# A change to a kernel

A Trainium2 kernel in Tile for eight cores. Each change is traced through the code before it is run; then its result is given, and at the end why.

## The inputs

From the reference program:

~~~python
D_MODEL = 1024
BATCH = 1
SEQ = 1024
DEPTH = 1
D_SSM = D_MODEL // 2
SSM_GROUP = 16
N_SSM_GROUPS = D_SSM // SSM_GROUP
SSM_STATE = 64
HEAD_DIM = 64
D_ATTN = D_MODEL - D_SSM
N_HEADS = D_ATTN // HEAD_DIM
N_KV_HEADS = 2
GQA = N_HEADS // N_KV_HEADS
D_KV = N_KV_HEADS * HEAD_DIM
D_IN = D_SSM + D_ATTN + 6 * D_KV + 3 * N_HEADS
CMP_BLOCK = 32
CMP_STRIDE = 16
SEL_BLOCK = 64
SEL_TOPK = 16
N_LOCAL_BLOCKS = 2
WINDOW = 512
Q_BLOCK = 128
N_BUCKETS = 32
MAX_DISTANCE = 128
N_GROUPS = 4
EXPERTS_PER_GROUP = 8
TOPK_EXPERT = 2
D_EXPERT = D_MODEL // 4
EPS = 1e-6
NEG = -1e30
BIG = 1e9
kernel_name = 'hymba_s5_nsa_hier_moe_block'
~~~

The reference program's inputs, by name, type and shape, before any split over the cores:

~~~text
x: bfloat16 [1, 1024, 1024]
norm1_g: bfloat16 [1, 1024]
norm2_g: bfloat16 [1, 1024]
final_g: bfloat16 [1024]
w_in: bfloat16 [1, 1024, 1816]
w_out: bfloat16 [1, 1024, 1024]
ssm_a_re: bfloat16 [1, 32, 64]
ssm_a_im: bfloat16 [1, 32, 64]
ssm_b_re: bfloat16 [1, 32, 64, 16]
ssm_b_im: bfloat16 [1, 32, 64, 16]
ssm_c_re: bfloat16 [1, 32, 16, 64]
ssm_c_im: bfloat16 [1, 32, 16, 64]
ssm_d: bfloat16 [1, 32, 16]
ssm_log_dt: bfloat16 [1, 32]
ssm_w_glu: bfloat16 [1, 512, 1024]
cmp_pos: bfloat16 [1, 2, 32, 64]
cmp_w1: bfloat16 [1, 2, 32, 64, 64]
cmp_w2: bfloat16 [1, 2, 64, 64]
rel_bias: bfloat16 [32, 8]
router_g_w: bfloat16 [1, 1024, 4]
router_g_b: bfloat16 [1, 4]
router_e_w: bfloat16 [1, 4, 1024, 8]
router_e_b: bfloat16 [1, 4, 8]
exp_w_gate: bfloat16 [1, 4, 8, 1024, 256]
exp_w_up: bfloat16 [1, 4, 8, 1024, 256]
exp_w_down: bfloat16 [1, 4, 8, 256, 1024]
~~~

## The kernel

This version passes the check below. Parts that the changes do not touch are left out, as marked.

~~~python
import itertools
import math
import numpy as np
import ml_dtypes
import concourse.bass as bass
import concourse.tile as tile
from concourse import mybir
F32 = mybir.dt.float32
BF = mybir.dt.bfloat16
FP16 = mybir.dt.float16
I32 = mybir.dt.int32
U32 = mybir.dt.uint32
ALU = mybir.AluOpType
ACT = mybir.ActivationFunctionType
AX = mybir.AxisListType
FILL = (0, 0, 1, 1, 0, 0, 1, 1, 1, 1, 1, 1, 1, 1, 1, 1, 0)
GROUPS = [list(range(8))]
CORES = ("core_a", "core_b", "hbm")
NEG = 1.0e30
CAP = 48
SHARE = {name: names[0] for names in (
    ("w_in", "eg"), ("skv", "ed"), ("wout", "every"), ("w1", "oneh"), ("sq", "sq2", "sq3"),
    ("xg", "x2"), ("sF", "x2g"), ("sqq", "h2_hl"), ("rqq", "x1"), ("qT", "h2_T"),
    ("sph", "sys", "y1_hl", "eyo0"), ("srn", "sg_x", "y1_T", "eyo1"), ("sE", "yg_hl", "exg0"), ("sft", "yg_T", "exg1"),
    ("sT", "yat_hl", "exg2"), ("sET", "cmo", "yat_T", "exg3"), ("sug", "sgl", "yk0"), ("sU", "hb", "yk1"), ("sW", "sg_y", "ra", "fin"),
    ("sR", "cT"), ("sX", "ce"),
    ("xh", "zt"), ("kvT0", "eyo2"), ("kvT1", "eyo3"), ("su", "y1"), ("xl", "g2"), ("u", "gf"),
) for name in names}
GC = math.sqrt(2.0 / math.pi)
def input_shard_spec():
    return {
        "x": (None, CORES, None),
        "ssm_a_re": (None, CORES, None),
        "ssm_a_im": (None, CORES, None),
        "ssm_b_re": (None, CORES, None, None),
        "ssm_b_im": (None, CORES, None, None),
        "ssm_c_re": (None, CORES, None, None),
        "ssm_c_im": (None, CORES, None, None),
        "ssm_d": (None, CORES, None),
        "ssm_log_dt": (None, CORES),
        "rel_bias": (None, CORES),
        "exp_w_gate": (None, ("core_a", "core_b"), "hbm", None, None),
        "exp_w_up": (None, ("core_a", "core_b"), "hbm", None, None),
        "exp_w_down": (None, ("core_a", "core_b"), "hbm", None, None),
    }
def _bucket(n):
    n = np.maximum(n, 0)
    nf = np.maximum(n, 1).astype(np.float32)
    large = 16 + (np.log(nf / 16) / math.log(8.0) * 16).astype(np.int32)
    return np.where(n < 16, n, np.minimum(large, 31))
def _constants():
    c = {}
    b16 = ml_dtypes.bfloat16
    eye = np.eye(128, dtype=np.float32)
    c["eye_b"] = eye.astype(b16)
    c["eye_h"] = eye.astype(np.float16)
    c["eye_f"] = np.concatenate([eye, np.zeros((128, 128), np.float32)], 1)
    c["shift_b"] = np.concatenate([eye, np.zeros((128, 128), np.float32)], 1).astype(b16)
    c["rev_b"] = eye[::-1].copy().astype(b16)
    rev119 = np.zeros((128, 128), np.float32)
    rev119[:119, :119] = np.eye(119)[::-1]
    c["rev119_b"] = rev119.astype(b16)
    k = np.arange(128)
    c["tri_b"] = (k[:, None] < k[None, :]).astype(b16)
    c["wmask_b"] = np.where(k[None, :] <= k[:, None], NEG, 0.0).astype(b16)
    d = np.arange(128)
    oh = np.zeros((32, 128), np.float32)
    oh[_bucket(d), d] += 1.0
    oh[31, :] -= 1.0
    c["oh_b"] = np.concatenate([-oh, -oh[:, ::-1]], 1).astype(b16)
    base = np.where(np.arange(2048) < 1023, NEG, 0.0).astype(np.float32)
    base = np.concatenate([base, np.where(np.arange(512) >= 256, NEG, 0.0).astype(np.float32)])
    c["base_f"] = base[None, :]
    jj = np.concatenate([np.arange(7, -1, -1), np.arange(1, 9)]).astype(np.float32)
    row = np.concatenate([jj, np.arange(128), np.arange(128)]).astype(np.float32)
    c["ramp_f"] = np.broadcast_to(row[None], (128, row.size)).copy()
    sel = np.zeros((16, 128), np.float32)
    sel[np.arange(16), 112 + np.arange(16)] = 1.0
    c["seld_f"] = np.concatenate([sel, np.eye(16, dtype=np.float32)], 1)
    small = np.zeros((128, 128), np.float32)
    small[:, 0:32] = np.arange(32)[None]
    e = np.arange(32)
    small[:, 32:64] = ((e % 4 // 2 * 8 + e // 4) * CAP)[None]
    small[:, 74] = 0.0
    small[:, 75] = 4096.0
    small[:, 64:72] = np.arange(8)[None]
    small[:, 72] = (np.arange(128) >= 31)
    small[:, 73] = np.arange(128)
    c["small_f"] = small
    vals = np.zeros((128, 2, 8, 4, 2), np.float32)
    vals[:, 0, :, :, 0] = np.arange(128)[:, None, None]
    vals[:, 1, :, :, 0] = (np.arange(8) * 128)[None, :, None]
    vals[:, 1, :, :, 1] = (np.arange(8) * CAP)[None, :, None] - 4096
    c["vals_b"] = vals.reshape(128, 128).astype(b16)
    c["iota_b"] = np.broadcast_to(np.arange(128)[None], (128, 128)).astype(b16).copy()
    return c
def _pack(names, c, dtype):
    where, parts, at = {}, [], 0
    for n in names:
        a = c[n]
        full = np.zeros((128, a.shape[1]), a.dtype)
        full[:a.shape[0]] = a
        where[n] = (at, at + a.shape[1])
        at += a.shape[1]
        parts.append(full)
    return np.concatenate(parts, 1).astype(dtype), where
def kernel(tc, ins, outs):
    _Kernel(tc, ins, outs).run()
class _Kernel:
    dbg = None
    def __init__(self, tc, ins, outs):
        self.tc, self.nc, self.ins, self.outs = tc, tc.nc, ins, outs
    def t(self, name, shape, dt=F32, **kw):
        if name in SHARE:
            kw["tag"] = SHARE[name]
        return self.sb.tile(shape, dt, name=name, **kw)
    def dump(self, name, ap):
        if self.dbg is not None:
            self.dbg(self.nc, name, ap)
    def tt(self, eng, out, a, b, op):
        return eng.tensor_tensor(out=out, in0=a, in1=b, op=op)
    def stt(self, out, a, s, b, op0, op1, **kw):
        return self.nc.vector.scalar_tensor_tensor(out=out, in0=a, scalar=s, in1=b, op0=op0, op1=op1, **kw)
    def a2a(self, out_ap, in_ap, shared, **kw):
        tc = self.tc
        with tc.collective(replica_groups=GROUPS, shared_outs=[shared], sems=1) as cc:
            inc = cc.remote_dma_broadcast_einops(out_ap, in_ap, remote_sem=cc.sems[0], **kw)
            cc.wait_inc(cc.sems[0], inc, acquire=[shared])
    def rsqrt_mean(self, out, ssq):
        nc = self.nc
        v = self.t(f"rs{self.uid()}", [128, 1])
        nc.vector.tensor_scalar(out=v[:], in0=ssq, scalar1=1.0 / 1024, scalar2=1e-6, op0=ALU.mult, op1=ALU.add)
        nc.gpsimd.tensor_tensor(out=out, in0=v[:], in1=self.mhalf[:], op=ALU.pow)
    _n = 0
    def uid(self):
        _Kernel._n += 1
        return _Kernel._n
    def run(self):
        tc = self.tc
        with tc.sbuf_pool(name="sb", bufs=1) as sb, tc.psum_pool(name="ps", bufs=1) as ps:
            self.sb, self.ps = sb, ps
            self.load()
            with tc.manual_schedule(engines={mybir.EngineType.PE}):
                self.project_in()
                self.tables()
                self.project()
                side = itertools.chain(self.ssm_prep(), self.ssm(), self.compress(), self.compressed(), self.glu())
                next(side)
                next(side)
                self.turn(side)
                self.attention(side)
                self.mix()
                self.route()
                self.experts()
                self.finish()
    def ps_s(self, shape=(128, 1024), dt=F32):
        return self.ps.tile(list(shape), dt, name="pss", tag="s", bufs=2)
    def ps_t(self, shape=(128, 8, 128), dt=BF):
        return self.ps.tile(list(shape), dt, name="pst", tag="tp", bufs=2)
    def ps_m(self, shape=(128, 512), dt=F32):
        return self.ps.tile(list(shape), dt, name="psm", tag="m", bufs=1)
    _x = 0
    def ps_x(self, shape=(128, 512), dt=F32):
        self._x += 1
        return (self.ps_m, self.ps_o)[self._x % 2](shape, dt)
    def ps_o(self, shape=(128, 512), dt=F32):
        return self.ps.tile(list(shape), dt, name="pso", tag="o", bufs=1)
    def load(self):
        nc, ins = self.nc, self.ins
        sy, gp = nc.sync, nc.gpsimd
        self.x = self.t("x", [128, 1024], BF)
        sy.dma_start(out=self.x[:], in_=ins["x"][0])
        consts = _constants()
        self.base = consts["base_f"]
        b16 = ml_dtypes.bfloat16
        self.c = {}
        def pack(name, names, np_dt, dt, eng):
            arr, where = _pack(names, consts, np_dt)
            d = nc.inline_tensor(arr, name="cst_" + name)
            tl = self.t("c_" + name, list(arr.shape), dt)
            eng.dma_start(out=tl[:], in_=d[:, :])
            for n, (lo, hi) in where.items():
                self.c[n] = tl[:, lo:hi]
        pack("b0", ("shift_b", "oh_b"), b16, BF, sy)
        self.c["eye_b"] = self.c["shift_b"][:, 0:128]
        g1 = self.t("g1", [128, 8], BF)
        sy.dma_start(out=g1[:], in_=ins["norm1_g"][0].rearrange("(k p) -> p k", p=128))
        self.g1 = g1
        ac = nc.scalar
        self.are = self.t("are", [128, 2], BF)
        self.aim = self.t("aim", [128, 2], BF)
        self.ldt = self.t("ldt", [128, 2], BF)
        for b in range(2):
            ac.dma_start(out=self.ldt[b * 64:(b + 1) * 64, :],
                         in_=ins["ssm_log_dt"][0].rearrange("(a b) -> b a", b=2)[b:b + 1, :].to_broadcast([64, 2]))
        for tl, n in ((self.are, "ssm_a_re"), (self.aim, "ssm_a_im")):
            ac.dma_start(out=tl[:], in_=ins[n][0].rearrange("(a b) p -> (b p) a", b=2))
        pack("f0", ("ramp_f", "seld_f"), np.float32, F32, sy)
        w = self.t("w_in", [128, 8, 1816], BF)
        wsrc = ins["w_in"][0].rearrange("(k p) c -> p k c", p=128)
        sy.dma_start(out=w[:, :, 1024:1536], in_=wsrc[:, :, 1024:1536])
        self.sb_b = self.t("sb_b", [128, 2, 2, 16], BF)
        for i, n in enumerate(("ssm_b_re", "ssm_b_im")):
            sy.dma_start(out=self.sb_b[:, :, i, :], in_=ins[n][0].rearrange("(a b) p h -> (b p) a h", b=2))
        self.sb_c = self.t("sb_c", [16, 2, 4, 64], BF)
        for i, n in enumerate(("ssm_c_re", "ssm_c_im")):
            sy.dma_start(out=self.sb_c[:, i], in_=ins[n][0].rearrange("g h p -> h g p"))
        self.dd = self.t("dd", [16, 4], BF)
# ... lines 209 to 214 left out
        td = nc.dram_tensor("t_dram", [2560], F32)
# ... lines 216 to 236 left out
    def behind(self, inst, first):
        self.tc.add_manual_dep(getattr(inst, "ins", inst), getattr(first, "ins", first).name,
                               mybir.DependencyInfo(mybir.DependencyClass.Sync, mybir.DependencyReason.DATA), reason="late load")
        return inst
    def load_w1(self, first):
        self.w1 = self.t("w1", [128, 32, 2, 64], BF)
        for r in range(2):
            for i in range(2):
                self.behind(self.nc.sync.dma_start(out=self.w1[r * 64:(r + 1) * 64, :, i],
                                                   in_=self.ins["cmp_w1"][0, i].rearrange("l d e -> d l e")), first)
    def load_late(self, first):
        nc, ins = self.nc, self.ins
        sy = nc.sync
        chain = [first, first]
        def ld(out, in_):
            chain.append(self.behind(sy.dma_start(out=out, in_=in_), chain[-2]))
# ... lines 253 to 283 left out
        self.ybuf = [nc.dram_tensor(f"yb_dram{h}", [8 * CAP, 1024], BF) for h in range(2)]
# ... lines 285 to 295 left out
    def project_in(self):
        nc, tc = self.nc, self.tc
        V, S, G, PE = nc.vector, nc.scalar, nc.gpsimd, nc.tensor
# ... lines 299 to 311 left out
        S.copy(out=xh[:], in_=xg[:])
# ... lines 313 to 319 left out
    def project(self):
        nc, tc = self.nc, self.tc
        V, S, G, PE = nc.vector, nc.scalar, nc.gpsimd, nc.tensor
        rstd, xh, xl = self.pj
        def mm(out, lo, n):
            for k in range(8):
                PE.matmul(out, xh[:, k, :], self.w_in[:, k, lo:lo + n], start=k == 0, stop=False)
            for k in range(8):
                PE.matmul(out, xl[:, k, :], self.w_in[:, k, lo:lo + n], start=False, stop=k == 7)
# ... lines 329 to 331 left out
        def spread(z, t0, t1):
            zz = z[:, 0:(t1 - t0) * 128].rearrange("p (t k d) -> p k t d", k=2, d=64)
            for k in range(2):
                S.activation(skv[:, k, 0, t0:t1, 0, :], zz[:, k], ACT.Copy, scale=rstd[:])
                self.stt(skv[:, k, 0, t0:t1, 1, :], zz[:, k], rstd[:], skv[:, k, 0, t0:t1, 0, :], ALU.mult, ALU.subtract)
            n = (t1 - t0) * 128
            src = [skv[:, k, 0, t0:t1].rearrange("p t l d -> p (t l d)").unsqueeze(1) for k in range(2)]
            dst = [skv[:, k, 1:4, t0:t1].rearrange("p j t l d -> p j (t l d)") for k in range(2)]
            V.tensor_copy(out=dst[0], in_=src[0].to_broadcast([128, 3, n]))
            S.copy(out=dst[1][:, 0:1], in_=src[1])
            V.tensor_copy(out=dst[1][:, 1:2], in_=src[1])
            G.tensor_copy(out=dst[1][:, 2:3], in_=src[1])
# ... lines 344 to 361 left out
        S.copy(out=qv[:, :, 3, :], in_=qv[:, :, 2, :])
# ... lines 363 to 370 left out
        ud = nc.dram_tensor("u_dram", [1024, 64], F32)
        pat = "R p S f -> S p R f"
        with tc.collective(replica_groups=GROUPS, shared_outs=[self.rkv[:], self.rqg[:], ud[:, :]], sems=3) as cc:
            n0 = cc.remote_dma_broadcast_einops(self.rkv[:].rearrange("p r t l d -> p r (t l d)"), skv[:].rearrange("p k j t l d -> p (k j) (t l d)"),
                                                remote_sem=cc.sems[0], rearrange=pat)
            n1 = cc.remote_dma_broadcast_einops(self.rqg[:], sq_[:], remote_sem=cc.sems[1], rearrange=pat)
            n2 = cc.remote_dma_broadcast_einops(ud[:, :].rearrange("(r p) f -> r p f", p=128), su[:], remote_sem=cc.sems[2], rearrange="R p S f -> S R p f")
            cc.wait_inc(cc.sems[0], n0, acquire=[self.rkv[:]])
            cc.wait_inc(cc.sems[1], n1, acquire=[self.rqg[:]])
            cc.wait_inc(cc.sems[2], n2, acquire=[ud[:, :]])
        self.rq = self.rqg[:, :, 0:256].rearrange("p r (a d) -> p r a d", a=4)
        self.tt(V, self.rg[:], self.rqg[:, :, 256:260], self.rqg[:, :, 260:264], ALU.add)
# ... lines 383 to 388 left out
    def ssm_prep(self):
        nc = self.nc
        V, S, G, PE = nc.vector, nc.scalar, nc.gpsimd, nc.tensor
# ... lines 392 to 407 left out
        MAGIC = 12582912.0
# ... lines 409 to 416 left out
        L = self.t("sL", [128, 2, 2, 16])
        self.tt(V, L[:], tr[:, :, :, 0:16], mag[:].unsqueeze(2).to_broadcast([128, 2, 2, 16]), mul)
        LI, LR = L[:, :, 0], L[:, :, 1]
# ... lines 420 to 449 left out
        E = self.t("sE", [128, 2, 2, 8, 16])
# ... lines 451 to 468 left out
        C = self.t("sC", [128, 2, 2, 16])
        V.tensor_copy(out=C[:], in_=cps[:])
        CN = self.t("sCN", [128, 2, 16])
        V.tensor_scalar(out=CN[:], in0=C[:, 1], scalar1=-1.0, scalar2=None, op0=mul)
        F = self.t("sF", [128, 2, 2, 2, 8, 16])
        G.memset(F[:], 0.0)
        ft = self.t("sft", [128, 2, 2, 8, 16])
        for a in range(2):
# ... lines 477 to 479 left out
            cn = CN[:, a].unsqueeze(1).to_broadcast(sh)
            for i, (p, r, op) in enumerate(((cr, cn, add), (cn, cr, sub))):
                self.tt(V, ft[:, a, 0], lr, p, mul)
                self.tt(V, ft[:, a, 1], li, r, mul)
# ... lines 484 to 486 left out
        CZ = self.t("sCZ", [128, 2, 2, 2, 16], BF)
# ... lines 488 to 495 left out
        EH = self.t("sEH", [128, 2, 2, 2, 128], BF)
# ... lines 497 to 506 left out
        K = self.t("sK", [128, 3, 64], BF)
# ... lines 508 to 518 left out
        T = self.t("sT", [128, 4, 8, 16])
# ... lines 520 to 525 left out
        ET = self.t("sET", [128, 2, 2, 128])
        V.tensor_copy(out=ET[:], in_=ep[:])
        self.s_state = (tr, mag, F, T, ET)
    def ssm(self):
        nc = self.nc
        V, S, G, PE = nc.vector, nc.scalar, nc.gpsimd, nc.tensor
# ... lines 532 to 539 left out
        U = self.t("sU", [128, 4, 128])
# ... lines 541 to 549 left out
        W = self.t("sW", [128, 2, 2, 128])
        X = self.t("sX", [128, 2, 2, 129])
# ... lines 552 to 559 left out
        R = self.t("sR", [128, 2, 2, 128])
# ... lines 561 to 582 left out
        yd = nc.dram_tensor("y_dram", [128, 512], F32)
        self.a2a(yd[:, :].rearrange("(c t) (r f) -> c t r f", t=8, r=8), ys[:].rearrange("p t g h -> p t (g h)"), yd[:, :],
                 rearrange="R (S c) t f -> S c t R f")
        self.y1 = self.t("y1", [128, 512])
        nc.gpsimd.dma_start(out=self.y1[:], in_=yd[:, :])
    def gelu(self, out, in_, shape, nm):
        S = self.nc.scalar
        a = self.t(nm + "_x", shape)
        b = self.t(nm + "_y", shape)
        S.activation(a[:], in_, ACT.Copy, scale=0.5)
        self.stt(b[:], in_, 0.08943, a[:], ALU.mult, ALU.mult)
        self.stt(b[:], b[:], 1.0, in_, ALU.add, ALU.mult)
        S.activation(b[:], b[:], ACT.Tanh, scale=GC)
        self.stt(out, b[:], 1.0, a[:], ALU.add, ALU.mult)
    def tables(self):
        nc = self.nc
        V, PE = nc.vector, nc.tensor
# ... lines 600 to 604 left out
        td = self.td
        nc.sync.dma_start(out=td[1023:1151].unsqueeze(0), in_=row[:, 0:128])
        nc.sync.dma_start(out=td[2176:2304].unsqueeze(0), in_=row[:, 128:256])
        near = self.t("near", [128, 256])
        far = self.t("farc", [119, 128])
        nc.sync.dma_start(out=near[:], in_=bass.AP(td, 2048, [[1, 128], [1, 256]]))
        nc.sync.dma_start(out=far[:], in_=bass.AP(td, 0, [[16, 119], [1, 128]]))
        self.near = self.t("nearb", [128, 2, 256], BF)
        self.cbias = self.t("cbias", [119, 2, 128], BF)
# ... lines 614 to 616 left out
    def tr8(self, dst, src, eng):
        p = self.ps_t()
        for r in range(8):
            self.nc.tensor.transpose(p[:, r, :], src(r), self.c["eye_b"][:])
        if eng is self.nc.scalar:
            eng.copy(out=dst, in_=p[:].rearrange("p r c -> p (r c)"))
        else:
            eng.tensor_copy(out=dst, in_=p[:].rearrange("p r c -> p (r c)"))
    def turn(self, side):
        nc = self.nc
        V, S = nc.vector, nc.scalar
        self.kvT = [self.t(f"kvT{i}", [128, 1024], BF) for i in range(4)]
        self.ksT, self.kwT = self.kvT[2], self.kvT[3]
        self.qT = self.t("qT", [128, 2, 1024], BF)
        for n, (i, tns) in enumerate(((2, 2), (3, 4))):
            self.tr8(self.kvT[i][:], lambda r: self.rkv[:, r, tns].rearrange("p l d -> p (l d)"), (V, S)[n % 2])
        next(side)
        for i in range(2):
            self.tr8(self.qT[:, i], lambda r: self.rq[:, r, 2 * i:2 * i + 2].rearrange("p l d -> p (l d)"), (V, S)[i])
        next(side)
    def compress(self):
        nc = self.nc
        V, S, G, PE = nc.vector, nc.scalar, nc.gpsimd, nc.tensor
# ... lines 640 to 675 left out
    def scores(self, s, b0, b1, q, keys, more):
        PE = self.nc.tensor
        qs = slice(q * 128, q * 128 + 128)
        PE.matmul(s[:, b0 * 128:b1 * 128], self.qT[:, 0, qs], keys, start=True, stop=False)
        for lo, hi, l, r in more:
            PE.matmul(s[:, lo * 128:hi * 128], l, r, start=False, stop=False)
        PE.matmul(s[:, b0 * 128:b1 * 128], self.qT[:, 1, qs], keys, start=False, stop=True)
    def attention(self, between):
        nc = self.nc
        V, S, G, PE = nc.vector, nc.scalar, nc.gpsimd, nc.tensor
# ... lines 686 to 695 left out
        def first(i):
# ... lines 697 to 711 left out
            m = self.sb.tile([128, 1], F32, name="am", tag="am", bufs=4)
            V.tensor_reduce(out=m[:], in_=s[:, 0:n], axis=AX.X, op=ALU.min)
            pr = self.sb.tile([128, 1024], FP16, name="apr", tag="apr", bufs=3)
            S.activation(pr[:, 0:n], s[:, 0:n], ACT.Exp, bias=m[:], scale=-1.0, accum_out=den[:, q, 1 + br:2 + br])
            st[i] = (pr, k0, nb)
        def second(i):
            pr, k0, nb = st[i]
            pt = self.ps_t(dt=FP16)
            for b in range(nb):
                PE.transpose(pt[:, b, :], pr[:, b * 128:(b + 1) * 128], c["eye_h"][:])
            pT = self.sb.tile([128, 8, 128], FP16, name="apT", tag="apT", bufs=2)
            S.copy(out=pT[:, 0:nb], in_=pt[:, 0:nb])
            st[i] = (pT, k0, nb)
        def third(i):
# ... lines 726 to 735 left out
            w = self.sb.tile([128, 2], F32, name="aw", tag="aw", bufs=3)
# ... lines 737 to 756 left out
    def compressed(self):
        nc = self.nc
        V, S, G, PE = nc.vector, nc.scalar, nc.gpsimd, nc.tensor
# ... lines 760 to 795 left out
    def split_T(self, src, n, nm, strided=False):
        nc = self.nc
        V, S = nc.vector, nc.scalar
        hl = self.t(nm + "_hl", [128, 2, n * 128], BF)
        S.copy(out=hl[:, 0], in_=src)
        self.tt(V, hl[:, 1], src, hl[:, 0], ALU.subtract)
        T = self.t(nm + "_T", [128, 2, n, 128], BF)
# ... lines 803 to 812 left out
    def glu(self):
        nc = self.nc
        V, S, G, PE = nc.vector, nc.scalar, nc.gpsimd, nc.tensor
# ... lines 816 to 829 left out
    def mix(self):
        nc = self.nc
        V, S, G, PE = nc.vector, nc.scalar, nc.gpsimd, nc.tensor
        ygT = self.ygT
        ra = self.t("ra", [128, 8, 64])
        self.a2a(ra[:], self.ya[:], ra[:], rearrange="R p S f -> S p R f")
        acc = [self.ps_m(), self.ps_o()]
        for i, T in enumerate((ygT, None)):
            if i == 1:
                T, _ = self.split_T(ra[:].rearrange("p r f -> p (r f)"), 4, "yat")
# ... lines 840 to 849 left out
        self.hT = self.t("h2_T", [128, 2, 8, 128], BF)
        for n in range(2):
            w = slice(n * 512, n * 512 + 512)
            self.tt(V, self.x1[:, w], acc[n][:], self.x[:, w], ALU.add)
            S.copy(out=hl[:, 0, w], in_=self.x1[:, w])
            self.tt(G, self.hb[:, w], self.x1[:, w], self.g2[:, w], ALU.mult)
            self.tt(V, hl[:, 1, w], self.x1[:, w], hl[:, 0, w], ALU.subtract)
            S.activation(sq[:, w], self.x1[:, w], ACT.Square, accum_out=ssq[:, n:n + 1])
            p = self.ps_t()
            for h in range(2):
                for k in range(4):
                    PE.transpose(p[:, 4 * h + k, :], hl[:, h, n * 512 + k:n * 512 + 512:4], self.c["eye_b"][:])
            for h, eng in ((0, S.copy), (1, V.tensor_copy)):
                eng(out=self.hT[:, h, 4 * n:4 * n + 4], in_=p[:, 4 * h:4 * h + 4])
        self.tt(V, ssq[:, 0:1], ssq[:, 0:1], ssq[:, 1:2], ALU.add)
        self.r2 = self.t("rstd2", [128, 1])
        self.rsqrt_mean(self.r2[:], ssq[:, 0:1])
        self.dump("x1", self.x1[:])
    def route(self):
        nc = self.nc
        V, S, G, PE = nc.vector, nc.scalar, nc.gpsimd, nc.tensor
        c = self.c
        sm = c["small_f"]
        r2 = self.r2
        lp = self.ps_m((128, 40))
        steps = [(h, w, k) for k in range(8) for h, w in ((0, 0), (0, 1), (1, 0))]
        for i, (h, w, k) in enumerate(steps):
            PE.matmul(lp[:], self.hT[:, h, k], self.rw[:, w, k], start=i == 0, stop=i == len(steps) - 1)
        lg = self.t("lg", [128, 40])
        self.stt(lg[:], lp[:], r2[:], self.rb[:], ALU.mult, ALU.add)
        gm = self.t("gm", [128, 8])
        gi = self.t("gi", [128, 8], U32)
        V.max(out=gm[:], in_=lg[:, 0:8])
        V.max_index(out=gi[:], in_max=gm[:], in_values=lg[:, 0:8])
        gid = self.t("gid", [128, 1])
        V.tensor_copy(out=gid[:], in_=gi[:, 0:1])
        pen = self.t("pen", [128, 4])
        V.tensor_scalar(out=pen[:], in0=sm[:, 64:68], scalar1=gid[:], scalar2=-1.0, op0=ALU.is_equal, op1=ALU.add)
        le = self.t("le", [128, 32])
        self.stt(le[:].rearrange("p (o e) -> p o e", o=4), pen[:].unsqueeze(2).to_broadcast([128, 4, 8]), NEG,
                 lg[:, 8:40].rearrange("p (o e) -> p o e", o=4), ALU.mult, ALU.add)
        em = self.t("em", [128, 8])
        ei = self.t("ei", [128, 8], U32)
        V.max(out=em[:], in_=le[:])
        V.max_index(out=ei[:], in_max=em[:], in_values=le[:])
        e2 = self.t("e2", [128, 2])
        V.tensor_copy(out=e2[:], in_=ei[:, 0:2])
        M = self.t("mk", [128, 2, 32], BF)
        for k in range(2):
            V.tensor_scalar(out=M[:, k], in0=sm[:, 0:32], scalar1=e2[:, k:k + 1], scalar2=None, op0=ALU.is_equal)
        pay = self.t("pay", [128, 66], BF)
        self.tt(V, pay[:, 0:32], M[:, 0], M[:, 1], ALU.add)
        rp = self.ps_o((128, 32))
        PE.matmul(rp[:], c["tri_b"][:], pay[:, 0:32], start=True, stop=False)
        PE.matmul(rp[:, 1:32:2], self.ones_b[:], pay[:, 0:32:2], start=False, stop=True)
        V.tensor_copy(out=pay[:, 64:65], in_=r2[:])
        self.tt(V, pay[:, 65:66], r2[:], pay[:, 64:65], ALU.subtract)
        V.tensor_copy(out=pay[:, 32:64], in_=rp[:])
        self.hall = nc.dram_tensor("h_all", [1024, 1024], BF)
        self.pall = self.t("pall", [128, 8, 66], BF)
        with self.tc.collective(replica_groups=GROUPS, shared_outs=[self.hall[:, :], self.pall[:]], sems=2) as cc:
            n0 = cc.remote_dma_broadcast_einops(self.hall[:, :].rearrange("(r p) d -> r p d", p=128), self.hb[:], remote_sem=cc.sems[0], repeat="R p d -> S R p d")
            n1 = cc.remote_dma_broadcast_einops(self.pall[:], pay[:], remote_sem=cc.sems[1], repeat="R p f -> S p R f")
            cc.wait_inc(cc.sems[0], n0, acquire=[self.hall[:, :]])
            cc.wait_inc(cc.sems[1], n1, acquire=[self.pall[:]])
        gx = self.t("gx", [128, 4])
        gd = self.t("gd", [128, 1])
        ngm = self.t("ngm", [128, 1])
        V.tensor_scalar(out=ngm[:], in0=gm[:, 0:1], scalar1=-1.0, scalar2=None, op0=ALU.mult)
        S.activation(gx[:], lg[:, 0:4], ACT.Exp, bias=ngm[:], accum_out=gd[:])
        dl = self.t("dl", [128, 1])
        self.tt(V, dl[:], em[:, 1:2], em[:, 0:1], ALU.subtract)
        S.activation(dl[:], dl[:], ACT.Exp)
        wk = self.t("wk", [128, 2])
        t1 = self.t("wt1", [128, 1])
        V.tensor_scalar(out=t1[:], in0=dl[:], scalar1=1.0, scalar2=gd[:], op0=ALU.add, op1=ALU.mult)
        V.reciprocal(out=wk[:, 0:1], in_=t1[:])
        self.tt(V, wk[:, 1:2], wk[:, 0:1], dl[:], ALU.mult)
        self.wk = wk
        rr = self.t("rr", [128, 2, 32])
        self.tt(V, rr[:, 0], rp[:], sm[:, 32:64], ALU.add)
        self.tt(V, rr[:, 1], rr[:, 0], M[:, 1], ALU.mult)
        self.tt(V, rr[:, 0], rr[:, 0], M[:, 0], ALU.mult)
        rs = self.t("rsum", [128, 2])
        V.tensor_reduce(out=rs[:], in_=rr[:], axis=AX.X, op=ALU.add)
        self.ret = self.t("ret", [128, 2], I32)
        V.tensor_copy(out=self.ret[:], in_=rs[:])
        self.dump("wk", wk[:]); self.dump("e2", e2[:]); self.dump("pay", pay[:])
    def experts(self):
        nc = self.nc
        V, S, G, PE = nc.vector, nc.scalar, nc.gpsimd, nc.tensor
        c = self.c
        pid = V.partition_id()
        me = self.t("me", [128, 2, 8, 4], BF)
        for a in range(2):
            V.tensor_copy(out=me[:, a], in_=self.pall[:, :, bass.ds(pid * 4 + 32 * a, 4)])
        mf = me[:, 0].rearrange("p r i -> p (r i)")
        sp = self.ps_m((128, 32))
        PE.matmul(sp[:], c["tri_b"][:], mf, start=True, stop=False)
        for r in range(1, 8):
            PE.matmul(sp[:, 4 * r:32], self.ones_b[:], mf[:, 0:32 - 4 * r], start=False, stop=r == 7)
        slot = self.t("slot", [128, 32])
        self.stt(slot[:], sp[:], 1.0, mf, ALU.add, ALU.mult)
        V.tensor_scalar(out=slot[:], in0=slot[:], scalar1=-1.0, scalar2=None, op0=ALU.add)
        vv = c["vals_b"].rearrange("p (a r i v) -> p a r i v", a=2, r=8, i=4)
        V.tensor_copy(out=vv[:, 0, :, :, 1], in_=me[:, 1])
        oh = self.t("oneh", [128, 4, 8, 128], BF)
        gx = self.t("gix", [128, 4, 2], U32)
        off = c["small_f"][:, 74:76]
        xgs = []
        for i in range(4):
            for r in range(8):
                V.tensor_scalar(out=oh[:, i, r], in0=c["iota_b"][:], scalar1=slot[:, r * 4 + i:r * 4 + i + 1], scalar2=None, op0=ALU.is_equal)
            ip = self.ps_t((128, 2), F32)
            for r in range(8):
                for a in range(2):
                    PE.matmul(ip[:], oh[:, i, r], vv[:, a, r, i], start=r == 0 and a == 0, stop=r == 7 and a == 1)
            self.tt(V, gx[:, i], ip[:], off, ALU.add)
            xg = self.t(f"exg{i}", [128, 1024], BF)
            G.indirect_dma_start(out=xg[:], out_offset=None, in_=self.hall[:, :],
                                 in_offset=bass.IndirectOffsetOnAxis(ap=gx[:, i, 0:1], axis=0))
            xgs.append(xg)
        rq = self.ps_m((128, 4, 2))
        for i in range(4):
            for r in range(8):
                PE.matmul(rq[:, i], oh[:, i, r], self.pall[:, r, 64:66], start=r == 0, stop=r == 7)
        rn = self.t("ern", [128, 3, 4])
        V.tensor_reduce(out=rn[:, 0], in_=rq[:], axis=AX.X, op=ALU.add)
        V.tensor_scalar(out=rn[:, 1], in0=rn[:, 0], scalar1=0.5, scalar2=None, op0=ALU.mult)
        self.tt(V, rn[:, 2], rn[:, 0], rn[:, 1], ALU.mult)
        rbuf = nc.dram_tensor("rb_dram", [16 * CAP, 1024], BF)
        hds = [None] * 4
        def up(i):
            xt = self.ps_t()
            for k in range(8):
                PE.transpose(xt[:, k, :], xgs[i][:, k * 128:(k + 1) * 128], c["eye_b"][:])
            xT = self.sb.tile([128, 8, 128], BF, name="exT", tag="exT", bufs=2)
            V.tensor_copy(out=xT[:, 0:4], in_=xt[:, 0:4])
            S.copy(out=xT[:, 4:8], in_=xt[:, 4:8])
            hp = self.ps_s((128, 512))
            for k in range(8):
                PE.matmul(hp[:], xT[:, k], self.eg[:, i, k], start=k == 0, stop=k == 7)
            sg = self.sb.tile([128, 256], F32, name="esg", tag="esg", bufs=2)
            S.activation(sg[:], hp[:, 0:256], ACT.Tanh, scale=rn[:, 1, i:i + 1])
            self.stt(sg[:], sg[:], 1.0, hp[:, 0:256], ALU.add, ALU.mult)
            hds[i] = self.sb.tile([128, 256], BF, name="ehd", tag="ehd", bufs=2)
            self.stt(hds[i][:], sg[:], rn[:, 2, i:i + 1], hp[:, 256:512], ALU.mult, ALU.mult)
        def down(i):
            ht = self.ps_t((128, 2, 128))
            for k in range(2):
                PE.transpose(ht[:, k, :], hds[i][:, k * 128:(k + 1) * 128], c["eye_b"][:])
            hT = self.sb.tile([128, 2, 128], BF, name="ehT", tag="ehT", bufs=2)
            V.tensor_copy(out=hT[:], in_=ht[:])
            yo = self.t(f"eyo{i}", [128, 1024], BF)
            for n in range(2):
                yp = (self.ps_m, self.ps_o)[n]()
                w = slice(n * 512, n * 512 + 512)
                for k in range(2):
                    PE.matmul(yp[:], hT[:, k], self.ed[:, i, k, w], start=k == 0, stop=k == 1)
                (V.tensor_copy, S.copy)[n](out=yo[:, w], in_=yp[:])
            ybuf = self.ybuf[i // 2]
            G.indirect_dma_start(out=ybuf[:, :], out_offset=bass.IndirectOffsetOnAxis(ap=gx[:, i, 1:2], axis=0),
                                 in_=yo[:], in_offset=None, bounds_check=8 * CAP - 1, oob_is_err=False)
            if i % 2:
                h = i // 2 * 8 * CAP
                part = rbuf[h:h + 8 * CAP, :]
                self.a2a(part.rearrange("(r c) d -> r c d", r=8), ybuf[:, :].rearrange("(s c) d -> s c d", s=8), part,
                         rearrange="R S c d -> S R c d")
        up(0)
        for i in range(4):
            if i < 3:
                up(i + 1)
            down(i)
        self.yk = []
        for k in range(2):
            y = self.t(f"yk{k}", [128, 1024], BF)
            G.indirect_dma_start(out=y[:], out_offset=None, in_=rbuf[:, :],
                                 in_offset=bass.IndirectOffsetOnAxis(ap=self.ret[:, k:k + 1], axis=0))
            self.yk.append(y)
    def finish(self):
        nc = self.nc
        V, S, G = nc.vector, nc.scalar, nc.gpsimd
        x2 = self.t("x2", [128, 1024])
        xg = self.t("x2g", [128, 1024])
        sq = self.t("sq3", [128, 1024], BF)
        ssq = self.t("ssq3", [128, 2])
        fin = self.t("fin", [128, 1024], BF)
        r = self.t("rstd3", [128, 1])
        halves = [slice(n * 512, n * 512 + 512) for n in range(2)]
        for n, w in enumerate(halves):
            self.stt(x2[:, w], self.yk[0][:, w], self.wk[:, 0:1], self.x1[:, w], ALU.mult, ALU.add)
        for n, w in enumerate(halves):
            self.stt(x2[:, w], self.yk[1][:, w], self.wk[:, 1:2], x2[:, w], ALU.mult, ALU.add)
            S.activation(sq[:, w], x2[:, w], ACT.Square, accum_out=ssq[:, n:n + 1])
            self.tt((G, V)[n], xg[:, w], x2[:, w], self.gf[:, w], ALU.mult)
        self.tt(V, ssq[:, 0:1], ssq[:, 0:1], ssq[:, 1:2], ALU.add)
        self.rsqrt_mean(r[:], ssq[:, 0:1])
        V.tensor_scalar(out=fin[:, halves[1]], in0=xg[:, halves[1]], scalar1=r[:], scalar2=None, op0=ALU.mult)
        S.activation(fin[:, halves[0]], xg[:, halves[0]], ACT.Copy, scale=r[:])
        every = self.t("every", [128, 8, 1024], BF)
        self.a2a(every[:], fin[:], every[:], repeat="R p f -> S p R f")
        nc.sync.dma_start(out=self.outs[0][0].rearrange("(r p) d -> p r d", p=128), in_=every[:])
~~~

## The check

Each version is built for the chip and then run in the instruction-level simulator with its race detector on. The run must end, and the outputs must be finite and agree with the reference within bounds. A version can fail by a data race, a semaphore race, a deadlock, NaN or inf, wrong values, a read of memory that it has not written, or a refusal by the build. The simulator fills memory that was never written with NaN and refuses most reads of bytes that still belong to an earlier tile. Tile gives a tile its slot at its first write; tiles of one tag take their slots in the order in which the code first writes them, while other ready work may be reordered; a deadlock over slots is found when the kernel is built.

## Change 1, to the kernel above

~~~diff
--- before.py
+++ after.py
@@ -5,6 +5,7 @@
 import concourse.bass as bass
 import concourse.tile as tile
 from concourse import mybir
+from concourse.replica_groups import get_cc_xor_peer_info
 F32 = mybir.dt.float32
 BF = mybir.dt.bfloat16
 FP16 = mybir.dt.float16
@@ -1047,5 +1048,15 @@
         V.tensor_scalar(out=fin[:, halves[1]], in0=xg[:, halves[1]], scalar1=r[:], scalar2=None, op0=ALU.mult)
         S.activation(fin[:, halves[0]], xg[:, halves[0]], ACT.Copy, scale=r[:])
         every = self.t("every", [128, 8, 1024], BF)
-        self.a2a(every[:], fin[:], every[:], repeat="R p f -> S p R f")
-        nc.sync.dma_start(out=self.outs[0][0].rearrange("(r p) d -> p r d", p=128), in_=every[:])
+        with self.tc.collective(replica_groups=GROUPS, shared_outs=[every[:]], sems=2) as cc:
+            for arm in self.tc.SwitchCoreId([mybir.EngineType.Pool, mybir.EngineType.SP], n=128):
+                rank = arm.logical % 8
+                for n, w in enumerate(halves):
+                    to = get_cc_xor_peer_info(arm.logical, rank)
+                    cc.remote_dma(every[:, rank, w], fin[:, w], remote_sem=cc.sems[n], pid=to.peer_pid,
+                                  routing_id=to.peer_routing_id, dma_engine_mask=to.peer_dma_mask)
+                if rank == 0:
+                    for n, w in enumerate(halves):
+                        inc = sum(bin(get_cc_xor_peer_info(arm.logical + r, r).peer_dma_mask).count("1") for r in range(8))
+                        cc.wait_inc(cc.sems[n], inc, acquire=[every[:, :, w]])
+                        nc.sync.dma_start(out=self.outs[0][0].rearrange("(r p) d -> p r d", p=128)[:, :, w], in_=every[:, :, w])
~~~

### Trace

1. The diff, in order.
- Import hunk: adds `get_cc_xor_peer_info`. It touches no buffer.
- `finish` hunk: removes the all-to-all broadcast `self.a2a(every[:], fin[:], every[:], repeat="R p f -> S p R f")` and the unconditional output DMA.
- It adds one collective with `sems=2` and shared output `every[:]`, with per-core arms on Pool and SP. Each arm has two `cc.remote_dma` sends, one per 512-column half. Only where `rank == 0` does it add two waits and two half-width output DMAs.
- Tile `every` (tag `every`, shared with `wout`), `fin` (tag `sW`) and their shapes are unchanged.

2. Names. `get_cc_xor_peer_info` is imported at module level. `halves` is defined earlier in `finish` as `[slice(0, 512), slice(512, 1024)]`. `every` is created just above its use. `GROUPS` is the existing group of eight. `fin` is written by `V.tensor_scalar(out=fin[:, halves[1]] ...)` and `S.activation(fin[:, halves[0]] ...)`, so each half has a writer before it is sent.

3. To whom does each core send? The name and arguments say the peer is the logical id xor the second argument.
- Core 0: `rank = 0`, peer 0 xor 0 = 0, writing `every[:, 0, w]`.
- Core 1: `rank = 1`, peer 1 xor 1 = 0, writing `every[:, 1, w]`.
- Core 5: peer 5 xor 5 = 0, writing `every[:, 5, w]`.
- Core 7: peer 0, writing `every[:, 7, w]`.

In an arm such as logical 13, rank is 5 and 13 xor 5 = 8, the base of its own octet. The broadcast has become a gather to rank 0. The core with rank r fills block r, as the removed pattern with `R` in the second free place did.

4. Do two remote writes overlap? The free dimensions are block `rank` and columns `w`. Eight ranks times two halves give sixteen disjoint [128, 512] bf16 pieces, together 128 x 8 x 1024. Every element is named once. The rows and columns sent are the same in source and destination, [128, 512] each.

5. Can the wait be met early or never? Half 0 uses `cc.sems[0]` and half 1 uses `cc.sems[1]`, so one half cannot fill the other's count. At rank 0, `inc` sums set bits over r = 0..7 of the mask for `get_cc_xor_peer_info(arm.logical + r, r)`. With logical 0 these calls are (0,0), (1,1), (2,2), ..., (7,7), exactly the calls the eight senders make. The masks summed are therefore the masks used.

The Trainium skill's DMA page says each participating engine's last descriptor posts a strongly ordered +1, and that only the full count means all data landed. A mask of m engines that posts m gives a sum equal to `inc`. Whether `remote_dma` posts exactly one per mask bit is inside the builder and not printed; the count is written to that convention. No printed line contradicts it.

6. Is the receiver ready when peers write? `every` has the tag of `wout`, which `mix` used earlier, on lines left out. The collective names `every[:]` in `shared_outs`, as `a2a` did through `shared_outs=[shared]`. That declaration covers the whole tile on every core, including the seven that receive nothing. The handover from `wout` is declared before peers send.

7. Does each output DMA read landed bytes? `cc.wait_inc(cc.sems[n], inc, acquire=[every[:, :, w]])` precedes `nc.sync.dma_start(... [:, :, w], in_=every[:, :, w])` for the same `n`. The acquire spans all eight blocks of that half, which is the range the DMA reads. The arms list SP beside Pool, so the sync queue's DMA has an engine in the switch. The second half has its own wait. Moving the DMA inside the collective changes its place but leaves an acquire ahead of it.

8. Can a deadlock arise from the loop order? In rank 0's arm both sends come first, in the completed inner loop, and only then the waits. The other ranks only send. Rank 0's own contribution is r = 0, peer itself, issued before its wait. No rank waits on something rank 0 sends afterwards, so no cycle shows. Ranks 1 to 7 get no increments in this collective and await none.

9. Operand legality: source and destination are SBUF tiles of the same dtype, 128 partitions, contiguous 1024-byte runs. The output DMA has 1024-byte runs per row, above the 512-byte line-rate size. The DRAM view `(r p) d -> p r d` sliced by columns matches [128, 8, 512]. Partitions come from dim 0 alone. Space is unchanged.

10. What of outputs on ranks 1 to 7? Formerly all eight cores wrote a full `self.outs[0][0]`; now only rank 0 does. If each core's output buffer were compared, seven would be unwritten and show NaN. The printed check says only that outputs must be finite and agree, and the printed spec shards inputs, saying nothing of outputs. No printed line requires a copy on each core, so this stays the main open risk.

11. Does fewer consumers leave `fin` unsafe? Nothing writes tag `sW` after `fin`, so a send still in flight meets no later writer in the printed code.

12. Weighing. The index, block, semaphore and mask arithmetic all agree. The riskiest new access is rank 0's read of `every[:, :, w]`, closed by the `wait_inc` on its own semaphore with the sum over eight senders. The remaining doubts are the outputs of the seven silent cores, which would surface as NaN, and the unprinted increment convention, which would surface as a hang if fewer than one per mask bit are posted. Neither is shown by a printed line, so the forecast is a pass with moderate confidence.

Verdict before the run: it passes the check (chance of passing: 62 in 100).

### Result

The version passed the check.

## Why change 1 passed

A near version read memory that it had not written, or went out of bounds:

~~~text
concourse.bass_interp.WorkerFailure: Worker process crashed during simulation: 2 (exit code 1), 3 (exit code 1), 4 (exit code 1), 5 (exit code 1), 6 (exit code 1), 7 (exit code 1), 8 (exit code 1)
Worker 2 raised RuntimeError: Attempt to read data for sbuf tensor every_1943 (id: 250) accessed memory that's potentially conflicting with
- wout_318 (line 117, id: 52)
(The other workers' errors are in this exception's `raised`, and on stderr.)
~~~

From that version to this one:

~~~diff
--- before.py
+++ after.py
@@ -1050,5 +1050,5 @@
         every = self.t("every", [128, 8, 1024], BF)
         with self.tc.collective(replica_groups=GROUPS, shared_outs=[every[:]], sems=2) as cc:
-            for arm in self.tc.SwitchCoreId([mybir.EngineType.Pool], n=128):
+            for arm in self.tc.SwitchCoreId([mybir.EngineType.Pool, mybir.EngineType.SP], n=128):
                 rank = arm.logical % 8
                 for n, w in enumerate(halves):
@@ -1060,4 +1060,3 @@
                         inc = sum(bin(get_cc_xor_peer_info(arm.logical + r, r).peer_dma_mask).count("1") for r in range(8))
                         cc.wait_inc(cc.sems[n], inc, acquire=[every[:, :, w]])
-        for w in halves:
-            nc.sync.dma_start(out=self.outs[0][0].rearrange("(r p) d -> p r d", p=128)[:, :, w], in_=every[:, :, w])
+                        nc.sync.dma_start(out=self.outs[0][0].rearrange("(r p) d -> p r d", p=128)[:, :, w], in_=every[:, :, w])
~~~

Only rank 0's `every` is filled: `get_cc_xor_peer_info(arm.logical, rank)` sends every core's piece to rank 0. On the other seven ranks nothing writes `every`, which by `SHARE` has the tag of `wout`. The easiest break is a core other than rank 0 reading it.

The near version's output DMAs stood after the switch, so all cores ran them. Workers 2 to 8 crashed and worker 1 is not listed. Worker 2's message names `every_1943` against `wout_318`: bytes still belonging to the earlier tile. The others' text is not printed; the same pair is likely, with worker 1 likely rank 0.

This version puts `nc.sync.dma_start(...)` under `if rank == 0:` and adds `mybir.EngineType.SP` to the arms, so only rank 0 reads `every`. The rule that refuses bytes of an earlier tile comes from the check's text and the message.

On rank 0, `cc.wait_inc(..., acquire=[every[:, :, w]])` runs nothing itself. It makes this core's later reads of that half wait for `inc`, and a dependent inside an arm waits for that arm's count. Each half has its own semaphore and sums the masks of all eight senders. The eight blocks and two halves are disjoint, so the read meets complete data.

The trace in hindsight. Steps 3, 5 and 7 decided it: the gather goes to rank 0, the summed masks match the senders, and the DMA inside the arm depends on the count. Step 10 came near the near version's fault but asked only about unwritten outputs; that ranks 1 to 7 must not read `every` is not stated.

Step 1 is false in "tag `every`, shared with `wout`": `SHARE` gives `names[0]`, so the tag is `wout`. Step 3 is false in "with `R` in the second free place": in `S p R f` the partition is `p`, so `R` is the first free dimension. Step 8 leans on "issued before its wait", which is the order of the code but is not what rules out a deadlock: `wait_inc` holds no engine, and inside the arm only the output DMAs wait for `inc`. Step 8 is false in "await none": the join after the switch pads the arms of ranks 1 to 7 up to rank 0's count, and the end of the kernel waits for every announced count.

Step 6 rested on left-out lines for `wout`'s use in `mix`. In the simulator, the result settles step 10's doubt about seven silent cores and step 5's about increments per mask bit. The chip is not run.

To carry over. When a broadcast becomes a gather to one core, check that every read of the gathered tile sits in that core's arm, with its engine listed in the switch, and that the announced count sums the masks of all senders.
